# A change to a kernel

A Trainium2 kernel in raw Bass. Each change is traced through the code before it is run; then its result is given, and at the end why.

## The inputs

From the reference program:

~~~python
D_MODEL = 1024
BATCH = 1
SEQ = 1024
DEPTH = 1
DEC_BATCH = 8
DEC_SEQ = 1
PAST_LEN = 8192
PAGE_SIZE = 128
HEAD_DIM = 64
D_MIX = D_MODEL
N_Q_HEADS = 8
N_KV_HEADS = 2
Q_PER_KV = N_Q_HEADS // N_KV_HEADS
D_ATTN = N_Q_HEADS * HEAD_DIM
D_KV = N_KV_HEADS * HEAD_DIM
D_CONV = D_MIX - D_ATTN
WINDOW = 128
ATT_BLOCK = 128
CONV_WIDTH = 31
CONV_STATE = CONV_WIDTH - 1
D_IN = D_ATTN + 2 * D_KV + 2 * D_CONV
N_KEYS = 128
N_EXPERTS = N_KEYS * N_KEYS
PEER_HEADS = 8
PEER_TOPK = 16
D_KEY = 256
D_HALF = D_KEY // 2
PEER_CHUNK = 256
D_PLE = 256
EPS = 1e-6
NEG = -1e30
kernel_name = 'hymba_conformer_swa_peer_step'
_drawn_inputs = setup_inputs
def setup_inputs(seed: int = 0) -> dict:
    key = jax.random.key(seed)
    ks = jax.random.split(key, 26)
    nrm = lambda k, shape, s: s * jax.random.normal(k, shape, jnp.float32)
    L = DEPTH
    return {
        'x_prompt': nrm(ks[0], (BATCH, SEQ, D_MODEL), 1.0),
        'x_sample': nrm(ks[1], (DEC_BATCH, DEC_SEQ, D_MODEL), 1.0),
        'cache_k': nrm(ks[2], (L, DEC_BATCH, WINDOW, N_KV_HEADS, HEAD_DIM), 1.0),
        'cache_v': nrm(ks[3], (L, DEC_BATCH, WINDOW, N_KV_HEADS, HEAD_DIM), 1.0),
        'state_conv': nrm(ks[4], (L, DEC_BATCH, CONV_STATE, D_CONV), 0.5),
        'p_prompt': nrm(ks[5], (L, BATCH, SEQ, D_PLE), 1.0),
        'p_sample': nrm(ks[6], (L, DEC_BATCH, DEC_SEQ, D_PLE), 1.0),
        'norm_mix': 1.0 + nrm(ks[7], (L, D_MODEL), 0.01),
        'w_in': nrm(ks[8], (L, D_MODEL, D_IN), D_MODEL ** -0.5),
        'q_gain': 1.0 + nrm(ks[9], (L, HEAD_DIM), 0.01),
        'k_gain': 1.0 + nrm(ks[10], (L, HEAD_DIM), 0.01),
        'attn_sinks': nrm(ks[11], (L, N_Q_HEADS), 0.5),
        'conv_dw_w': nrm(ks[12], (L, CONV_WIDTH, D_CONV), CONV_WIDTH ** -0.5),
        'conv_dw_b': nrm(ks[13], (L, D_CONV), 0.01),
        'conv_ln_g': 1.0 + nrm(ks[14], (L, D_CONV), 0.01),
        'conv_ln_b': nrm(ks[15], (L, D_CONV), 0.01),
        'w_out': nrm(ks[16], (L, D_MIX, D_MODEL), D_MIX ** -0.5),
        'norm_ffn': 1.0 + nrm(ks[17], (L, D_MODEL), 0.01),
        'peer_wq': nrm(ks[18], (L, D_MODEL, PEER_HEADS * D_KEY), D_MODEL ** -0.5),
        'peer_sub_keys': nrm(ks[19], (L, 2, N_KEYS, D_HALF), D_HALF ** -0.5),
        'peer_u': nrm(ks[20], (L, N_EXPERTS, D_MODEL), D_MODEL ** -0.5),
        'peer_v': nrm(ks[21], (L, N_EXPERTS, D_MODEL), PEER_HEADS ** -0.5),
        'norm_ple': 1.0 + nrm(ks[22], (L, D_MODEL), 0.01),
        'w_ple_proj': nrm(ks[23], (L, D_PLE, D_MODEL), D_PLE ** -0.5),
        'w_ple_gate': nrm(ks[24], (L, D_MODEL, D_MODEL), D_MODEL ** -0.5),
    }
def setup_inputs(seed=0):
    import zlib
    import numpy as np
    out = dict(_drawn_inputs(seed))
    spreads = {}
    factors = {'norm_mix': 4.67,
     'q_gain': 8.0,
     'k_gain': 5.15,
     'conv_dw_b': 3.571,
     'conv_ln_g': 21.601,
     'conv_ln_b': 18.775,
     'norm_ffn': 12.784,
     'norm_ple': 200.0,
     'attn_sinks': 33.562}
    for name, (base, spread) in spreads.items():
        noise = np.random.default_rng([zlib.crc32(name.encode()), seed]).standard_normal(out[name].shape)
        drawn = base * np.exp(spread * noise) if base else spread * noise
        out[name] = __import__('jax').numpy.asarray(drawn.astype(out[name].dtype))
    for name, factor in factors.items():
        out[name] = (out[name] * factor).astype(out[name].dtype)
    return out
~~~

## The kernel

This version passes the check below. Parts that the changes do not touch are left out, as marked.

~~~python
import concourse.bass as bass
from concourse import mybir
from contextlib import ExitStack
F32 = mybir.dt.float32
U32 = mybir.dt.uint32
ALU = mybir.AluOpType
ACT = mybir.ActivationFunctionType
AX = mybir.AxisListType
P = 128
D = 1024
KD = D // P
SEQ = 1024
NT = SEQ // P
NB = 8
HEADS, KV, HD = 8, 2, 64
# ... lines 16 to 19 left out
TAPS = 31
# ... lines 21 to 23 left out
WIN = 2 * P
SKEYS = P + 1
# ... lines 26 to 28 left out
ARENA = 52900
BANK = 512
PH = 8
TOPK = 16
NKEY = 128
CHOICES = PH * TOPK
DPLE = 256
RING = 8
PAIRS = CHOICES // (2 * RING)
# ... lines 38 to 45 left out
class Chain:
    def __init__(self, eng, sem, base=0):
        self.eng, self.sem, self.base, self.n = eng, sem, base, 0
    def link(self, ins):
        self.n += 1
        ins.then_inc(self.sem, 1)
        self.eng.wait_ge(self.sem, self.base + self.n)
def carve(arena, start):
    at = [start]
    def take(*shape):
        size = 1
        for s in shape:
            size *= s
        view = arena[:, at[0]:at[0] + size]
        at[0] += size
        if len(shape) == 2:
            view = view.rearrange("p (a b) -> p a b", b=shape[1])
        elif len(shape) == 3:
            view = view.rearrange("p (a b c) -> p a b c", b=shape[1], c=shape[2])
        return view
    take.at = at
# ... lines 67 to 69 left out
def hymba_step(nc, x_prompt, x_sample, cache_k, cache_v, state_conv, p_prompt, p_sample, norm_mix, w_in,
# ... lines 71 to 74 left out
    with ExitStack() as ctx:
        def sb(name, shape, dt=F32):
            return ctx.enter_context(nc.sbuf_tensor(name, shape, dt))
        ident = sb("ident", [P, P])
        eps = sb("eps", [P, 1])
        norm_cols = sb("norm_cols", [P, 2, KD])
        arena = sb("arena", [P, ARENA])
        ahead = carve(arena, 0)
# ... lines 83 to 104 stand in the diff
        ZB = ctx.enter_context(nc.psum_tensor("ZB", [P, 4 * BANK], F32))
        TB = ctx.enter_context(nc.psum_tensor("TB", [P, 4 * BANK], F32))
        take = carve(arena, 0)
# ... lines 108 to 110 left out
        x_res = take(D)
        xn = take(D)
        hT = take(KD, P)
# ... lines 114 to 121 left out
        bias = take(HEADS, WIN)
# ... lines 123 to 125 left out
        mixedT = take(KD, P)
# ... lines 127 to 131 left out
        norm_rows = take(P)
# ... lines 133 to 142 left out
        take.at[0] = s_take.at[0]
# ... lines 144 to 146 left out
        keysT = bias.rearrange("p a b -> p (a b)")[:, 0:NB * SKEYS].rearrange("p (b k) -> p b k", k=SKEYS)
# ... lines 148 to 154 left out
        top, ntop, esink = stat[:, 33:41], stat[:, 41:49], stat[:, 49:57]
# ... lines 156 to 159 left out
        const_made, const_in, out_w_in = sem("const_made"), sem("const_in"), sem("w_out_in")
# ... lines 161 to 163 left out
        x_landed, res_landed, x1_stored = sem("x_landed"), sem("x_res_landed"), sem("x1_stored")
# ... lines 165 to 169 left out
        p_ready, pT_ready, pT_copied, att_ready, att_copied = sem("probs_ready"), sem("probsT_ready"), sem("probsT_copied"), sem("att_ready"), sem("att_copied")
        conv_done, c_ready, cvar_ready, crms_ready = sem("conv_done"), sem("conv_tok_ready"), sem("conv_var_ready"), sem("conv_rms_ready")
        ln_ready, lnT_ready, cy_ready, mix_ready, o_ready, x1_ready = (sem(n) for n in ("ln_ready", "lnT_ready", "conv_affine_ready", "mixed_ready", "w_out_ready", "x1_ready"))
# ... lines 173 to 175 left out
        act_step, dve_step, act_on, dve_on, pool_on = sem("act_step"), sem("dve_step"), sem("act_on"), sem("dve_on"), sem("pool_on")
# ... lines 177 to 183 left out
        def hold(eng, carrier, s, value):
            eng.wait_ge(s, value)
            eng.sem_inc(carrier, 1)
        block = ctx.enter_context(nc.Block())
        @block.sync
        def _(sp):
# ... lines 190 to 204 left out
            for b in range(NB):
                sp.dma_start(sink_rows[b * HEADS:(b + 1) * HEADS, :],
                             attn_sinks[0].rearrange("(h o) -> h o", o=1)).then_inc(const_in, 16)
# ... lines 208 to 210 left out
                             w_out[kv * GROUP * HD:(kv + 1) * GROUP * HD, :].rearrange("(i d) n -> d i n", d=HD)
                             ).then_inc(out_w_in, 16)
# ... lines 213 to 219 stand in the diff
            sp.dma_start(new_conv_sample[0, :, 0:HIST - 1, :], state_conv[:, 1:HIST, :]).then_inc(copied_over, 16)
            def swap_residual(t):
                sp.wait_ge(x1_ready, t)
                sp.dma_start(x1[bass.ds(t - 1, 1), :, :].rearrange("o p d -> (o p) d"), x_res).then_inc(x1_stored, 16)
                sp.wait_ge(x1_stored, t * 16)
                sp.dma_start(x_res, x_prompt[0, bass.ds(t * P, P), :]).then_inc(res_landed, 16)
            load_x(2)
# ... lines 227 to 232 stand in the diff
            sp.wait_ge(qk_ready, NT)
            sp.dma_start(new_k_prompt[0, 0].rearrange("w h d -> w (h d)"), qk[:, QW:QW + KW]).then_inc(tail_stored, 16)
            sp.wait_ge(v_ready, NT)
            sp.dma_start(new_v_prompt[0, 0].rearrange("w h d -> w (h d)"), vwin[:, 1, :]).then_inc(tail_stored, 16)
            sp.wait_ge(glu_ready, NT)
            sp.dma_start(new_conv_prompt[0, 0], glu[P - HIST:P, :]).then_inc(tail_stored, 16)
# ... lines 239 to 309 left out
        def _(act):
# ... lines 311 to 342 left out
            def prompt_tile(t, next_rows, norm_rows):
                steps = Chain(act, act_step, t * A_STEPS + A_FIRST)
                act.wait_ge(m_ready, t + 1)
                for h in range(HEADS):
                    steps.link(nc.scalar.activation(probs[:, h, :], probs[:, h, :], ACT.Exp, bias=ntop[:, h:h + 1],
                                                    accum_out=den[:, h:h + 1]))
# ... lines 349 to 377 left out
            t, R, rows = NT, NB, HEADS * NB
# ... lines 379 to 384 left out
            for kv in range(KV):
                half = slice(kv * HD, (kv + 1) * HD)
# ... lines 387 to 403 left out
            nc.scalar.activation(new_T[0:NB, 0:rows], TB[0:NB, 2 * BANK:2 * BANK + rows], ACT.Copy).then_inc(pT_copied, 1)
            act.wait_ge(att_ready, t + 1)
            for kv in range(KV):
                half = slice(kv * HD, (kv + 1) * HD)
                last = nc.scalar.activation(mixedT[half, 0:GROUP, 0:NB],
                                            TB[half, 3 * BANK:3 * BANK + rows].rearrange("p (b h) -> p h b", h=HEADS)
                                            [:, kv * GROUP:(kv + 1) * GROUP, :], ACT.Copy)
# ... lines 411 to 416 stand in the diff
        @block.vector
        def _(dve):
            def x_norm(t, R, steps):
                dve.wait_ge(squared, t + 1)
                steps.link(nc.vector.reciprocal(rstd[0:R, :], rms[0:R, :]))
                nc.vector.tensor_scalar(xn[0:R, :], x_in[0:R, :], rstd[0:R, :], None, ALU.mult).then_inc(xn_ready, 1)
# ... lines 423 to 451 left out
            def conv_norm(t, R, steps):
# ... lines 453 to 457 left out
                steps.link(nc.vector.reciprocal(rstd_c[0:R, :], rms_c[0:R, :]))
                nc.vector.tensor_scalar(xn[0:R, 0:CONV], TB[0:R, BANK:2 * BANK], mv[0:R, 0:1], rstd_c[0:R, :], ALU.subtract,
                                        ALU.mult).then_inc(ln_ready, 1)
# ... lines 461 to 470 stand in the diff
                    if j == 0:
                        last = nc.vector.tensor_scalar(acc[:, c, :], src, w, chan[:, c, TAPS:TAPS + 1], ALU.mult, ALU.add)
# ... lines 473 to 524 left out
            dve.wait_ge(const_made, 3)
# ... lines 526 to 528 left out
                prompt_tile(t, P, P)
            prompt_tile(NT - 2, P, NB)
# ... lines 531 to 537 stand in the diff
            steps.link(nc.vector.scalar_tensor_tensor(out=s_probs, in0=TB[0:rows, 0:SKEYS], scalar=HD ** -0.5,
                                                      in1=sbias[0:rows, 0:SKEYS], op0=ALU.mult, op1=ALU.add))
# ... lines 540 to 542 left out
            nc.vector.tensor_scalar(ntop[0:rows, 0:1], top[0:rows, 0:1], -1.0, None, ALU.mult).then_inc(m_ready, 1)
# ... lines 544 to 546 left out
            TT(acc[:, :, 0:NB], acc[:, :, 0:NB], chan[:, :, TAPS:TAPS + 1].to_broadcast([P, CT, NB]), ALU.add).then_inc(conv_done, 1)
            dve.wait_ge(e_ready, t + 1)
            steps.link(TT(den[0:rows, 0:1], den[0:rows, 0:1], esink[0:rows, 0:1], ALU.add))
            steps.link(nc.vector.reciprocal(rden[0:rows, 0:1], den[0:rows, 0:1]))
# ... lines 551 to 558 stand in the diff
                return nc.tensor.transpose(out, src, ident[0:rows, 0:rows])
            def x_transposes(t, R, beside=None):
                if beside is not None:
                    pe.wait_ge(gluT_copied, beside + 1)
                pe.wait_ge(xn_ready, t + 1)
                for k in range(KD):
                    last = transpose(ZB[:, k * P:k * P + R], xn[0:R, k * P:(k + 1) * P], R)
                last.then_inc(xT_ready, 1)
# ... lines 567 to 583 left out
            def scores(t):
                pe.wait_ge(qk_copied, t + 1)
                for h in range(HEADS):
                    kv, i = divmod(h, GROUP)
                    half = slice(kv * HD, (kv + 1) * HD)
                    last = nc.tensor.matmul(TB[:, h * WIN:(h + 1) * WIN], qT[half, i, :], kwin[half, :], start=True, stop=True)
                last.then_inc(s_ready, 1)
            def conv_norm(t, R):
# ... lines 592 to 595 left out
                last.then_inc(c_ready, 1)
                pe.wait_ge(ln_ready, t + 1)
# ... lines 598 to 607 stand in the diff
            pe.wait_ge(rows_in, 6 * 16)
            for c in range(CT):
                transpose(TB[:, c * P:c * P + TAPS + 3], chan_rows[0:TAPS + 3, c * P:(c + 1) * P], TAPS + 3)
            transpose(TB[:, BANK:BANK + 2 * KD], norm_rows[0:2 * KD, :], 2 * KD).then_inc(cols_T, 1)
            pe.wait_ge(cols_made, 2)
            def prompt_tile(t, next_rows, norm_rows, first=False):
# ... lines 614 to 625 left out
                for h in range(HEADS):
                    kv, i = divmod(h, GROUP)
                    half = slice(kv * HD, (kv + 1) * HD)
# ... lines 629 to 632 left out
                project(next_rows, (3,)).then_inc(z_ready, 1)
                conv_norm(t, P)
                pe.wait_ge(att_copied, t + 1)
# ... lines 636 to 648 stand in the diff
            pe.wait_ge(hT_ready, 1)
            for k in range(KD):
# ... lines 651 to 662 left out
            t, rows = NT, HEADS * NB
            pe.wait_ge(samples_in, 4 * 16)
            pe.wait_ge(new_glu_taken, 1)
# ... lines 666 to 682 stand in the diff
            pe.wait_ge(pT_copied, t + 1)
            out = TB[:, 3 * BANK:3 * BANK + rows]
            nc.tensor.matmul(out, vwin[0:NB, 1, :], new_T[0:NB, 0:rows], start=True, stop=False)
            for b in range(NB):
# ... lines 687 to 701 stand in the diff
        QB = ctx.enter_context(nc.psum_tensor("QB", [P, 4 * BANK], F32))
        TP = ctx.enter_context(nc.psum_tensor("TP", [P, 2 * BANK], F32))
# ... lines 704 to 710 stand in the diff
        gatesT = take(NB)
        dots8, gelu8, w8 = take(NB), take(NB), take(NB)
        dots16 = take(2 * RING)
        dots = take(CHOICES)
        sums = take(PH)
        idx = take(2, RING).bitcast(U32)
# ... lines 717 to 736 stand in the diff
        top_i = take(2 * PH, TOPK).bitcast(U32)
        top_f = take(2 * PH, TOPK)
        best = take(PH, TOPK)
        best_i = take(PH, TOPK).bitcast(U32)
        part_i = take(CHOICES).bitcast(U32)
        part = take(CHOICES)
# ... lines 743 to 749 stand in the diff
        assert take.at[0] <= AHEAD, take.at[0]
        wq = [wq_main[:, k, :] for k in range(KD - 1)] + [wq_last]
        h_bc = wq_main.rearrange("p k n -> p (k n)")[:, 0:NB * D].rearrange("p (n d) -> p n d", d=D)
# ... lines 753 to 765 stand in the diff
        landed = [sem(f"rows_landed{i}") for i in range(RING)]
# ... lines 767 to 769 left out
        h3T_ready, h3T_copied, pT_ready, pT_copied = sem("h3T_ready"), sem("h3T_copied"), sem("pT_ready"), sem("pT_copied")
# ... lines 771 to 780 stand in the diff
        def mixed_slot(turn, i, vp, vd):
# ... lines 782 to 786 left out
        def _(sp):
            def load_rank(q):
                sp.wait_ge(h_copied, q)
                sp.dma_start(xq, x1[bass.ds(q, 1), :, :].rearrange("o p d -> (o p) d")).then_inc(xq_landed, 16)
            def load_finish(f, first=False):
# ... lines 792 to 794 left out
                sp.dma_start(xf, x1[bass.ds(f, 1), :, :].rearrange("o p d -> (o p) d")).then_inc(xf_landed, 16)
                sp.dma_start(p_rows, p_prompt[0, bass.ds(f * P, P), :]).then_inc(p_landed, 16)
# ... lines 797 to 808 stand in the diff
                load_finish(t)
            sp.wait_ge(hn_ready, NT + 1)
            sp.dma_start(h_dram, xq[0:NB, :]).then_inc(s_stored, 16)
            sp.wait_ge(q_ready, NT + 1)
            sp.wait_ge(s_stored, 16)
            for n in range(NB):
                sp.dma_start(h_bc[:, n, :], h_dram[n].partition_broadcast(P)).then_inc(hbc_landed, 16)
# ... lines 816 to 832 left out
        def _(pool):
# ... lines 834 to 842 left out
            def gather_pair(pair, table, number, freed):
                for half in range(2):
                    nc.gpsimd.tensor_copy(idx[:, half, :], current[:, bass.ds((2 * pair + half) * RING, RING)]
                                          ).then_inc(idx_copied, 1)
                    hold(pool, pool_on, idx_copied, number + half + 1)
                    for i in range(RING):
                        if freed(half, i) is not None:
# ... lines 850 to 858 stand in the diff
                    return u_used, u + turn * RING + i + 1
# ... lines 860 to 862 left out
                    return mixed_slot(turn, i, vp, vd)
# ... lines 864 to 870 stand in the diff
                with pool.Fori(1, PE_PAIRS) as pair:
                    gather_pair(pair, peer_v, n + 2 * pair, lambda half, i: v_freed(2 * pair + half - 1, i))
# ... lines 873 to 888 left out
        def _(act):
            def rank_norm(q):
                steps = Chain(act, act_q, q * ACT_Q)
                hold(act, act_on, xq_landed, (q + 1) * 16)
                steps.link(nc.scalar.activation(q_flat[:, 0:D], xq, ACT.Square, accum_out=ssq))
                nc.scalar.activation(rms, ssq, ACT.Sqrt, bias=eps[:, :], scale=1.0 / D).then_inc(xq_rms, 1)
                assert steps.n == ACT_Q
            def rank(q):
                act.wait_ge(hnT_ready, q + 1)
                nc.scalar.activation(hT, TP[:, :].rearrange("p (k t) -> p k t", t=P), ACT.Copy).then_inc(hT_copied, 1)
                act.wait_ge(q_ready, q + 1)
                nc.scalar.activation(q_flat, QB[:, :], ACT.Copy).then_inc(q_copied, 1)
                act.wait_ge(sc_ready, q + 1)
                nc.scalar.activation(scores.rearrange("p a b -> p (a b)"), QB[:, :], ACT.Copy).then_inc(sc_copied, 1)
# ... lines 903 to 917 left out
            def diagonal(t, count, slot, choice, first):
                if not first:
                    hold(act, act_on, vp_used, t * PE_STEPS + count - DIAGS + 1)
                nc.scalar.activation(diag[:, slot, :], ident[:, :], ACT.Copy,
                                     scale=weights[:, bass.ds(choice, 1)]).then_inc(diag_ready, 1)
            def tile(t, first):
# ... lines 924 to 935 left out
                with act.Fori(PE_PAIRS, PAIRS) as pair:
                    for half in range(2):
                        for i in range(PE_SLOTS):
# ... lines 939 to 948 stand in the diff
                tile(t, False)
            finish(NT - 1, P)
            act.wait_ge(u_used, NT * CHOICES + NB)
            nc.scalar.activation(gelu8, dots8, ACT.Gelu).then_inc(gelu_ready, 1)
            finish(NT, NB)
        DVE_Q, DVE_F, DVE_K, DVE_W = 1, 2, 21, 3
        TT = nc.vector.tensor_tensor
        @block.vector
        def _(dve):
            def normalise(q):
                steps = Chain(dve, dve_q, q * DVE_Q)
                dve.wait_ge(xq_rms, q + 1)
                steps.link(nc.vector.reciprocal(rstd, rms))
                nc.vector.scalar_tensor_tensor(out=xq, in0=xq, scalar=rstd, in1=gain, op0=ALU.mult, op1=ALU.mult).then_inc(hn_ready, 1)
                assert steps.n == DVE_Q
            def take_h(q):
                hold(dve, dve_on, hn_ready, q + 1)
# ... lines 966 to 1014 stand in the diff
                    dve.wait_ge(landed[i], (t * 2 * CHOICES // RING + 2 * pair + s // RING + 1) * 16)
                    if s == 0 and not first:
                        dve.wait_ge(dots_copied, t * PAIRS + pair)
                    nc.vector.tensor_tensor_reduce(out=rows[:, i, :], in0=rows[:, i, :], in1=h, scale=1.0, scalar=0.0,
                                                   op0=ALU.mult, op1=ALU.add, accum_out=dots16[:, s:s + 1]).then_inc(u_used, 1)
# ... lines 1020 to 1055 left out
            def tile(t, first):
# ... lines 1057 to 1072 left out
                assert steps.n == DVE_W
                dve.wait_ge(gelu_ready, t + 1)
# ... lines 1075 to 1090 stand in the diff
            steps = Chain(dve, dve_w, NT * DVE_W)
            normalise_gates(NT, NB, steps).then_inc(g8_ready, 1)
# ... lines 1093 to 1104 left out
            TT(w_cols, eye8, w8.unsqueeze(2).to_broadcast([P, NB, NB]), ALU.mult).then_inc(cols_ready, 1)
# ... lines 1106 to 1108 left out
            finish_sum(NT, NB)
        @block.tensor
# ... lines 1111 to 1131 stand in the diff
                for k in range(2):
                    last = transpose(QB[:, k * P:k * P + R], p_rows[0:R, k * P:(k + 1) * P], R)
# ... lines 1134 to 1164 left out
            def tile(t, first):
# ... lines 1166 to 1171 left out
                with pe.Fori(1, PE_PAIRS) as pair:
                    add_pair(t, pair)
# ... lines 1174 to 1189 stand in the diff
            pe.wait_ge(cols_ready, 1)
            for n in range(NB):
                pe.wait_ge(landed[n], (NT * 2 * CHOICES // RING + 2) * 16)
# ... lines 1193 to 1218 left out
~~~

## The check

Each version is built for the chip and then run in the instruction-level simulator with its race detector on. The run must end, and the outputs must be finite and agree with the reference within bounds. A version can fail by a data race, a semaphore race, a deadlock, NaN or inf, wrong values, a read of memory that it has not written, or a refusal by the build. The simulator fills memory that was never written with NaN and refuses most reads of bytes that still belong to an earlier tile.

## Change 1, to the kernel above

~~~diff
--- before.py
+++ after.py
@@ -83,22 +83,34 @@
         wq_main = ahead(KD - 1, 2 * PH * P)
         main_end = ahead.at[0]
         ahead.at[0] = AHEAD
-        wq_last = ahead(2 * PH * P)
-        w_gate = ahead(KD, D)
-        wq_in, w_fin_in = ctx.enter_context(nc.semaphore("wq_in")), ctx.enter_context(nc.semaphore("w_finish_in"))
-        weights = (wq_main, wq_last, w_gate, wq_in, w_fin_in)
+        ranking = dict(
+            wq_main=wq_main,
+            wq_last=ahead(2 * PH * P),
+            xq=ahead(D),
+            gain=ahead(D),
+            key_rows=ahead(2, P),
+            keysT=ahead(2, NKEY),
+            hT=ahead(KD, P),
+            q_cand=ahead(2 * PH, P),
+            scores=ahead(2 * PH, NKEY),
+            current=ahead(CHOICES).bitcast(U32),
+            small=ahead(8))
+        for name in ("wq_in", "rank_rows_in", "xq_landed", "xq_rms", "hn_ready", "hnT_ready", "hT_copied", "keysT_ready",
+                     "keysT_copied", "act_rank_step", "dve_rank_step"):
+            ranking[name] = ctx.enter_context(nc.semaphore(name))
         x1 = nc.dram_tensor("x1", (NT + 1, P, D), F32, kind="Internal").ap()
         mixer(nc, ident, eps, norm_cols, arena, x1, x_prompt, x_sample, cache_k[0], cache_v[0], state_conv[0],
               norm_mix, w_in[0], q_gain, k_gain, attn_sinks, conv_dw_w[0], conv_dw_b, conv_ln_g, conv_ln_b,
               w_out[0], norm_ple, new_k_prompt, new_v_prompt, new_conv_prompt, new_k_sample, new_v_sample,
-              new_conv_sample, weights, peer_wq[0], w_ple_gate[0])
-        experts(nc, ident, eps, norm_cols, arena, main_end, ahead.at[0], x1, p_prompt[0], p_sample[0], norm_ffn,
-                peer_sub_keys[0], peer_u[0], peer_v[0], w_ple_proj[0], weights, y_prompt, y_sample)
+              new_conv_sample, ranking, norm_ffn, peer_wq[0], peer_sub_keys[0])
+        experts(nc, ident, eps, norm_cols, arena, main_end, ahead.at[0], x1, p_prompt[0], p_sample[0],
+                peer_u[0], peer_v[0], w_ple_proj[0], w_ple_gate[0], ranking, y_prompt, y_sample)
 def mixer(nc, ident, eps, norm_cols, arena, x1, x_prompt, x_sample, cache_k, cache_v, state_conv, norm_mix, w_in,
           q_gain, k_gain, attn_sinks, conv_dw_w, conv_dw_b, conv_ln_g, conv_ln_b, w_out, norm_ple,
-          new_k_prompt, new_v_prompt, new_conv_prompt, new_k_sample, new_v_sample, new_conv_sample, weights,
-          peer_wq, w_ple_gate):
-    wq_main, wq_last, w_gate, wq_in, w_fin_in = weights
+          new_k_prompt, new_v_prompt, new_conv_prompt, new_k_sample, new_v_sample, new_conv_sample, ranking,
+          norm_ffn, peer_wq, sub_keys):
+    wq_main, wq_last, wq_in = ranking["wq_main"], ranking["wq_last"], ranking["wq_in"]
+    xq, small = ranking["xq"], ranking["small"]
     with ExitStack() as ctx:
         def sem(name):
             return ctx.enter_context(nc.semaphore(name))
@@ -213,7 +225,8 @@
             sp.dma_start(wout_w[:, GROUP:KD, :], w_out[QW:D, :].rearrange("(k p) n -> p k n", p=P)).then_inc(out_w_in, 16)
             sp.dma_start(x_res, x_prompt[0, 0:P, :]).then_inc(res_landed, 16)
             sp.dma_start(wq_last, peer_wq[(KD - 1) * P:D, :]).then_inc(wq_in, 16)
-            sp.dma_start(w_gate, w_ple_gate.rearrange("(k p) n -> p k n", p=P)).then_inc(w_fin_in, 16)
+            sp.dma_start(ranking["gain"], norm_ffn[0].partition_broadcast(P)).then_inc(ranking["rank_rows_in"], 16)
+            sp.dma_start(ranking["key_rows"], sub_keys.rearrange("s k d -> k s d")).then_inc(ranking["rank_rows_in"], 16)
             for b in range(NB):
                 sp.dma_start(new_k_sample[0, b, 0:P - 1], cache_k[b, 1:P]).then_inc(copied_over, 16)
                 sp.dma_start(new_v_sample[0, b, 0:P - 1], cache_v[b, 1:P]).then_inc(copied_over, 16)
@@ -227,6 +240,8 @@
             with sp.Fori(1, NT - 2) as t:
                 load_x(t + 2)
                 swap_residual(t)
+            sp.wait_ge(x1_stored, 16)
+            sp.dma_start(xq, x1[0]).then_inc(ranking["xq_landed"], 16)
             sp.wait_ge(xn_ready, NT)
             sp.dma_start(x_in[0:NB, :], x_sample[:, 0, :]).then_inc(x_landed, 16)
             swap_residual(NT - 2)
@@ -411,6 +426,15 @@
             last.then_inc(att_copied, 1)
             conv_rms(t, R)
             conv_affine(t, R)
+            act.wait_ge(ranking["xq_landed"], 16)
+            Chain(act, ranking["act_rank_step"]).link(nc.scalar.activation(
+                ranking["q_cand"].rearrange("p a b -> p (a b)")[:, 0:D], xq, ACT.Square, accum_out=small[:, 0:1]))
+            nc.scalar.activation(small[:, 1:2], small[:, 0:1], ACT.Sqrt, bias=eps[:, :], scale=1.0 / D).then_inc(ranking["xq_rms"], 1)
+            act.wait_ge(ranking["hnT_ready"], 1)
+            nc.scalar.activation(ranking["hT"], TB[:, 0:D].rearrange("p (k t) -> p k t", t=P), ACT.Copy).then_inc(ranking["hT_copied"], 1)
+            act.wait_ge(ranking["keysT_ready"], 1)
+            nc.scalar.activation(ranking["keysT"], TB[:, 3 * BANK:3 * BANK + 2 * P].rearrange("p (s k) -> p s k", s=2),
+                                 ACT.Copy).then_inc(ranking["keysT_copied"], 1)
         FIRST_TAPS, EARLY_TAPS = 7, 7
         D_FIRST, D_STEPS = 4 + FIRST_TAPS, 42
         TT = nc.vector.tensor_tensor
@@ -461,10 +485,10 @@
             def silu(t, R):
                 dve.wait_ge(cy_ready, t + 1)
                 TT(mixedT[:, GROUP:KD, 0:R], conv_y[:, :, 0:R], conv_s[:, :, 0:R], ALU.mult).then_inc(mix_ready, 1)
-            def residual(t, R):
+            def residual(t, R, bank=2):
                 dve.wait_ge(o_ready, t + 1)
                 dve.wait_ge(res_landed, (t + 1) * 16)
-                TT(x_res[0:R, :], ZB[0:R, 2 * BANK:4 * BANK], x_res[0:R, :], ALU.add).then_inc(x1_ready, 1)
+                TT(x_res[0:R, :], ZB[0:R, bank * BANK:(bank + 2) * BANK], x_res[0:R, :], ALU.add).then_inc(x1_ready, 1)
             def conv_tap(j):
                 for c in range(CT):
                     src, w = gluT[:, c, j:j + P], chan[:, c, j:j + 1]
@@ -531,7 +555,6 @@
             prompt_tile(NT - 1, NB, 0)
             t, R, rows = NT, NB, HEADS * NB
             steps = Chain(dve, dve_step, t * D_STEPS + D_FIRST - 1 - FIRST_TAPS)
-            residual(t - 1, P)
             dve.wait_ge(s_ready, t + 1)
             dve.wait_ge(sbias_in, NB * 16)
             s0 = sink_rows[0:rows, :]
@@ -551,8 +574,14 @@
             steps.link(nc.vector.tensor_scalar(s_probs, s_probs, rden[0:rows, 0:1], None, ALU.mult))
             nc.vector.tensor_scalar(new_rows[0:rows, 0:NB], own[0:rows, :], s_probs[:, P:P + 1], None, ALU.mult).then_inc(p_ready, 1)
             conv_norm(t, R, steps)
+            residual(t - 1, P)
             silu(t, R)
-            residual(t, R)
+            dve.wait_ge(ranking["xq_rms"], 1)
+            dve.wait_ge(ranking["rank_rows_in"], 2 * 16)
+            Chain(dve, ranking["dve_rank_step"]).link(nc.vector.reciprocal(small[:, 2:3], small[:, 1:2]))
+            nc.vector.scalar_tensor_tensor(out=xq, in0=xq, scalar=small[:, 2:3], in1=ranking["gain"], op0=ALU.mult,
+                                           op1=ALU.mult).then_inc(ranking["hn_ready"], 1)
+            residual(t, R, bank=0)
         @block.tensor
         def _(pe):
             def transpose(out, src, rows):
@@ -598,10 +627,10 @@
                 for c in range(CT):
                     last = transpose(TB[:, 2 * BANK + c * P:2 * BANK + c * P + R], xn[0:R, c * P:(c + 1) * P], R)
                 last.then_inc(lnT_ready, 1)
-            def mixed_out(t, R, part, banks=(0, 1)):
+            def mixed_out(t, R, part, banks=(0, 1), first_bank=2):
                 for c in banks:
                     for k in range(part * GROUP, (part + 1) * GROUP):
-                        last = nc.tensor.matmul(ZB[0:R, (2 + c) * BANK:(3 + c) * BANK], mixedT[:, k, 0:R],
+                        last = nc.tensor.matmul(ZB[0:R, (first_bank + c) * BANK:(first_bank + c + 1) * BANK], mixedT[:, k, 0:R],
                                                 wout_w[:, k, c * BANK:(c + 1) * BANK], start=(k == 0), stop=(k == KD - 1))
                 return last
             pe.wait_ge(const_made, 1)
@@ -636,13 +665,13 @@
                 heads_and_glu(t + 1, next_rows)
                 if first:
                     pe.wait_ge(out_w_in, 3 * 16)
+                if not norm_rows:
+                    return
                 mixed_out(t, P, 0, banks=(0,))
-                if next_rows == P:
-                    pe.wait_ge(cy_ready, t + 1)
-                    scores(t + 1)
+                pe.wait_ge(cy_ready, t + 1)
+                scores(t + 1)
                 mixed_out(t, P, 0, banks=(1,))
-                if norm_rows:
-                    x_transposes(t + 2, norm_rows, beside=t + 1)
+                x_transposes(t + 2, norm_rows, beside=t + 1)
                 pe.wait_ge(mix_ready, t + 1)
                 mixed_out(t, P, 1).then_inc(o_ready, 1)
             x_transposes(0, P)
@@ -666,17 +695,21 @@
             for b in range(NB):
                 last = transpose(ZB[:, b * P:(b + 1) * P], k_rows[:, b, :], P)
             last.then_inc(kT_ready, 1)
+            pe.wait_ge(cy_ready, t)
             for g in range(2):
                 for c in range(CT):
                     at = 2 * BANK + (g * CT + c) * P
                     last = transpose(TB[:, at:at + 4 * HIST], st_rows[0:4 * HIST, g, c * P:(c + 1) * P], 4 * HIST)
             last.then_inc(stT_ready, 1)
+            mixed_out(t - 1, P, 0)
             pe.wait_ge(kT_copied, 1)
             pe.wait_ge(hist_ready, 1)
             for b in range(NB):
                 last = nc.tensor.matmul(TB[0:rows, 0:SKEYS], q_blocks[:, b * rows:(b + 1) * rows], keysT[:, b, :],
                                         start=(b == 0), stop=(b == NB - 1))
             last.then_inc(s_ready, 1)
+            pe.wait_ge(mix_ready, t)
+            mixed_out(t - 1, P, 1).then_inc(o_ready, 1)
             pe.wait_ge(p_ready, t + 1)
             transpose(TB[:, BANK:BANK + rows], s_probs[:, 0:P], rows)
             transpose(TB[:, 2 * BANK:2 * BANK + rows], new_rows[0:rows, :], rows).then_inc(pT_ready, 1)
@@ -687,15 +720,26 @@
                 cols = slice(b * HEADS, (b + 1) * HEADS)
                 last = nc.tensor.matmul(out[:, cols], v_rows[:, b, :], s_probsT[:, cols], start=False, stop=(b == NB - 1))
             last.then_inc(att_ready, 1)
+            pe.wait_ge(att_copied, t + 1)
+            pe.wait_ge(ranking["rank_rows_in"], 2 * 16)
+            for s in range(2):
+                last = transpose(TB[:, 3 * BANK + s * P:3 * BANK + (s + 1) * P], ranking["key_rows"][:, s, :], P)
+            last.then_inc(ranking["keysT_ready"], 1)
             conv_norm(t, NB)
-            pe.wait_ge(att_copied, t + 1)
-            pe.wait_ge(x1_ready, t)
-            mixed_out(t, NB, 0)
+            mixed_out(t, NB, 0, first_bank=0)
             pe.wait_ge(mix_ready, t + 1)
-            mixed_out(t, NB, 1).then_inc(o_ready, 1)
-def experts(nc, ident, eps, norm_cols, arena, main_end, ahead_end, x1, p_prompt, p_sample, norm_ffn, sub_keys,
-            peer_u, peer_v, w_ple_proj, weights, y_prompt, y_sample):
-    wq_main, wq_last, w_gate, wq_in, w_fin_in = weights
+            mixed_out(t, NB, 1, first_bank=0).then_inc(o_ready, 1)
+            pe.wait_ge(ranking["hn_ready"], 1)
+            for k in range(KD):
+                last = transpose(TB[:, k * P:(k + 1) * P], xq[:, k * P:(k + 1) * P], P)
+            last.then_inc(ranking["hnT_ready"], 1)
+def experts(nc, ident, eps, norm_cols, arena, main_end, ahead_end, x1, p_prompt, p_sample, peer_u, peer_v,
+            w_ple_proj, w_ple_gate, ranking, y_prompt, y_sample):
+    wq_main, wq_last, wq_in = ranking["wq_main"], ranking["wq_last"], ranking["wq_in"]
+    xq, gain, keysT, hT, q_cand, scores, current, small = (ranking[n] for n in (
+        "xq", "gain", "keysT", "hT", "q_cand", "scores", "current", "small"))
+    xq_landed, xq_rms, hn_ready, hnT_ready, hT_copied, act_q, dve_q = (ranking[n] for n in (
+        "xq_landed", "xq_rms", "hn_ready", "hnT_ready", "hT_copied", "act_rank_step", "dve_rank_step"))
     with ExitStack() as ctx:
         def sem(name):
             return ctx.enter_context(nc.semaphore(name))
@@ -704,7 +748,6 @@
         VA = ctx.enter_context(nc.psum_tensor("VA", [P, 2 * BANK], F32))
         take = carve(arena, ahead_end)
         iota16 = take(TOPK)
-        small = take(8)
         eye8 = take(NB, NB)
         w_cols = take(NB, NB)
         idxT = take(NB).bitcast(U32)
@@ -717,20 +760,14 @@
         assert take.at[0] <= ARENA, take.at[0]
         take = carve(arena, main_end)
         w_ple = take(DPLE // P, D)
+        w_gate = take(KD, D)
         rows = take(RING, D)
         diag = take(DIAGS, P)
-        xq = take(D)
         h = take(D)
         xf = take(D)
         h3 = take(D)
         ple = take(D)
-        hT = take(KD, P)
-        q_cand = take(2 * PH, P)
-        scores = take(2 * PH, NKEY)
         match = take(CHOICES, TOPK)
-        gain = take(D)
-        keysT = take(2, NKEY)
-        key_rows = take(2, P)
         p_rows = take(DPLE)
         pT = take(2, P)
         top = take(2 * PH, TOPK)
@@ -743,7 +780,6 @@
         first_key = take(CHOICES)
         second_key = take(CHOICES)
         chosen = take(CHOICES).bitcast(U32)
-        current = take(CHOICES).bitcast(U32)
         gelu = take(CHOICES)
         weights = take(CHOICES)
         gates = take(CHOICES)
@@ -753,13 +789,12 @@
         cand = q_cand.rearrange("p a b -> p (a b)").rearrange("p (h c) -> p h c", c=TOPK * TOPK)
         q_flat = q_cand.rearrange("p a b -> p (a b)")
         best_flat = best.rearrange("p h k -> p (h k)")
+        sc_flat = scores.rearrange("p a b -> p (a b)")
         ssq, rms, rstd, ssq2, rms2, rstd2 = (small[:, i:i + 1] for i in range(6))
         choice_dram = nc.dram_tensor("sample_choices", (NB, CHOICES), U32, kind="Internal").ap()
         gates_dram = nc.dram_tensor("sample_gates", (NB, CHOICES), F32, kind="Internal").ap()
         h_dram = nc.dram_tensor("sample_h", (NB, D), F32, kind="Internal").ap()
-        const_in, const_made = sem("b_const_in"), sem("b_const_made")
-        keysT_ready, keysT_copied = sem("keysT_ready"), sem("keysT_copied")
-        xq_landed, xq_rms, hn_ready, hnT_ready, hT_copied = sem("xq_landed"), sem("xq_rms"), sem("hn_ready"), sem("hnT_ready"), sem("hT_copied")
+        const_made, w_fin_in = sem("b_const_made"), sem("w_finish_in")
         q_ready, q_copied, sc_ready, sc_copied = sem("q_ready"), sem("q_copied"), sem("key_scores_ready"), sem("key_scores_copied")
         chosen_ready, chosen_taken, gate_shifted, gexp_ready = sem("chosen_ready"), sem("chosen_taken"), sem("gate_shifted"), sem("gate_exp_ready")
         h_copied, idx_copied = sem("h_copied"), sem("idx_copied")
@@ -771,10 +806,12 @@
         fin_ready, fin_copied, y_ready, y_stored = sem("finish_products_ready"), sem("finish_copied"), sem("y_ready"), sem("y_stored")
         s_stored, hbc_landed, idxT_landed, gT_landed = (sem(n) for n in ("sample_scratch_stored", "sample_h_landed", "sample_idx_landed", "sample_gates_landed"))
         g8_ready, cols_ready = sem("sample_gates_ready"), sem("weight_cols_ready")
-        act_q, act_f, dve_q, dve_f, dve_k, dve_w, dve_on, act_on, pool_on = (sem(n) for n in (
-            "act_rank_step", "act_finish_step", "dve_rank_step", "dve_finish_step", "dve_choose_step", "dve_weigh_step",
+        act_f, dve_f, dve_k, dve_w, dve_on, act_on, pool_on = (sem(n) for n in (
+            "act_finish_step", "dve_finish_step", "dve_choose_step", "dve_weigh_step",
             "b_dve_on", "b_act_on", "b_pool_on"))
         pool_step = sem("b_pool_step")
+        half_q_ready, half_q_copied, half_sc_ready, half_sc_copied, half_chosen, half_taken = (sem(n) for n in (
+            "first_q_ready", "first_q_copied", "first_scores_ready", "first_scores_copied", "first_chosen", "first_chosen_taken"))
         def hold(eng, carrier, s, value):
             eng.wait_ge(s, value)
             eng.sem_inc(carrier, 1)
@@ -797,12 +834,10 @@
             def store(f):
                 sp.wait_ge(y_ready, f + 1)
                 sp.dma_start(y_prompt[0, bass.ds(f * P, P), :], xf).then_inc(y_stored, 16)
-            sp.dma_start(xq, x1[0]).then_inc(xq_landed, 16)
-            sp.dma_start(gain, norm_ffn[0].partition_broadcast(P)).then_inc(const_in, 16)
-            sp.dma_start(key_rows, sub_keys.rearrange("s k d -> k s d")).then_inc(const_in, 16)
             sp.dma_start(w_ple, w_ple_proj.rearrange("(k p) n -> p k n", p=P)).then_inc(w_fin_in, 16)
             load_rank(1)
             load_finish(0, first=True)
+            sp.dma_start(w_gate, w_ple_gate.rearrange("(k p) n -> p k n", p=P)).then_inc(w_fin_in, 16)
             with sp.Fori(1, NT) as t:
                 load_rank(t + 1)
                 store(t - 1)
@@ -850,9 +885,15 @@
                             hold(pool, pool_on, *freed(half, i))
                         gather(table, i, idx[:, half, i:i + 1])
             def tile(t, first):
-                hold(pool, pool_on, chosen_ready, t + 1)
-                nc.gpsimd.tensor_copy(current, chosen).then_inc(chosen_taken, 1)
-                hold(pool, pool_on, chosen_taken, t + 1)
+                half = CHOICES // 2
+                if first:
+                    pool.wait_ge(half_chosen, 1)
+                    nc.gpsimd.tensor_copy(current[:, 0:half], chosen[:, 0:half]).then_inc(half_taken, 1)
+                    pool.wait_ge(half_taken, 1)
+                else:
+                    hold(pool, pool_on, chosen_ready, t + 1)
+                    nc.gpsimd.tensor_copy(current, chosen).then_inc(chosen_taken, 1)
+                    hold(pool, pool_on, chosen_taken, t + 1)
                 u, vp, vd = t * CHOICES, t * PE_STEPS, t * DVE_STEPS
                 n = t * 2 * CHOICES // RING
                 def u_freed(turn, i):
@@ -864,7 +905,13 @@
                 def last_tile(i):
                     return None if first else mixed_slot(0, i, vp - PE_FIRST - PE_SLOTS, vd - DVE_SLOTS)
                 gather_pair(0, peer_u, n, lambda half, i: u_freed(0, i) if half else last_tile(i))
-                with pool.Fori(1, PAIRS) as pair:
+                if first:
+                    with pool.Fori(1, PAIRS // 2) as pair:
+                        gather_pair(pair, peer_u, n + 2 * pair, lambda half, i: u_freed(2 * pair + half - 1, i))
+                    pool.wait_ge(chosen_ready, 1)
+                    nc.gpsimd.tensor_copy(current[:, half:CHOICES], chosen[:, half:CHOICES]).then_inc(chosen_taken, 1)
+                    pool.wait_ge(chosen_taken, 1)
+                with pool.Fori(PAIRS // 2 if first else 1, PAIRS) as pair:
                     gather_pair(pair, peer_u, n + 2 * pair, lambda half, i: u_freed(2 * pair + half - 1, i))
                 n += CHOICES // RING
                 gather_pair(0, peer_v, n, lambda half, i: v_freed(0, i) if half else u_freed(2 * PAIRS - 1, i))
@@ -939,10 +986,14 @@
                             k = half * PE_SLOTS + i
                             diagonal(t, PE_FIRST + (pair - PE_PAIRS) * 2 * PE_SLOTS + k, k % DIAGS, (2 * pair + half) * RING + i, False)
                 exponentials(t + 1)
-            act.wait_ge(keysT_ready, 1)
-            nc.scalar.activation(keysT, TP[:, 0:2 * P].rearrange("p (s k) -> p s k", s=2), ACT.Copy).then_inc(keysT_copied, 1)
-            rank_norm(0)
-            rank(0)
+            act.wait_ge(half_q_ready, 1)
+            nc.scalar.activation(q_flat[:, 0:D], QB[:, 0:D], ACT.Copy).then_inc(half_q_copied, 1)
+            act.wait_ge(half_sc_ready, 1)
+            nc.scalar.activation(sc_flat[:, 0:D], QB[:, 0:D], ACT.Copy).then_inc(half_sc_copied, 1)
+            act.wait_ge(q_ready, 1)
+            nc.scalar.activation(q_flat[:, D:2 * D], QB[:, D:2 * D], ACT.Copy).then_inc(q_copied, 1)
+            act.wait_ge(sc_ready, 1)
+            nc.scalar.activation(sc_flat[:, D:2 * D], QB[:, D:2 * D], ACT.Copy).then_inc(sc_copied, 1)
             exponentials(0)
             tile(0, True)
             with act.Fori(1, NT) as t:
@@ -966,49 +1017,50 @@
                 dve.wait_ge(hnT_ready, q + 1)
                 nc.vector.tensor_copy(h, xq).then_inc(h_copied, 1)
                 hold(dve, dve_on, h_copied, q + 1)
-            def choose(q, first):
-                steps = Chain(dve, dve_k, q * DVE_K)
+            def choose(q, h0, h1, steps):
+                heads, n_heads = slice(h0, h1), h1 - h0
+                lists, picks = slice(2 * h0, 2 * h1), slice(h0 * TOPK, h1 * TOPK)
                 def step(ins):
                     steps.link(ins)
                     dve.sem_inc(dve_on, 1)
-                def best16(values, n, out, out_i, lists):
+                def best16(values, out, out_i, which):
                     for half in range(2):
                         part8 = slice(8 * half, 8 * half + 8)
-                        for m in range(lists):
+                        for m in range(which.start, which.stop):
                             last = nc.vector.max(out[:, m, part8], values[:, m, :])
                         step(last)
-                        for m in range(lists):
+                        for m in range(which.start, which.stop):
                             last = nc.vector.max_index(out_i[:, m, part8], out[:, m, part8], values[:, m, :])
                         step(last)
                         if half == 0:
-                            for m in range(lists):
+                            for m in range(which.start, which.stop):
                                 last = nc.vector.match_replace(values[:, m, :], out[:, m, part8], values[:, m, :], -3.0e38)
                             step(last)
-                hold(dve, dve_on, sc_copied, q + 1)
-                best16(scores, NKEY, top, top_i, 2 * PH)
-                nc.vector.tensor_copy(top_f, top_i)
-                pairs = cand.rearrange("p h (i j) -> p h i j", j=TOPK)
-                halves = top.rearrange("p (h s) k -> p h s k", s=2)
-                step(TT(pairs, halves[:, :, 0, :].unsqueeze(3).to_broadcast([P, PH, TOPK, TOPK]),
-                        halves[:, :, 1, :].unsqueeze(2).to_broadcast([P, PH, TOPK, TOPK]), ALU.add))
-                best16(cand, TOPK * TOPK, best, best_i, PH)
-                keys = top_f.rearrange("p (h s) k -> p h s k", s=2)
-                flat_i = best_i.rearrange("p h k -> p (h k)")
+                best16(scores, top, top_i, lists)
+                nc.vector.tensor_copy(top_f[:, lists, :], top_i[:, lists, :])
+                pairs = cand[:, heads, :].rearrange("p h (i j) -> p h i j", j=TOPK)
+                halves = top[:, lists, :].rearrange("p (h s) k -> p h s k", s=2)
+                step(TT(pairs, halves[:, :, 0, :].unsqueeze(3).to_broadcast([P, n_heads, TOPK, TOPK]),
+                        halves[:, :, 1, :].unsqueeze(2).to_broadcast([P, n_heads, TOPK, TOPK]), ALU.add))
+                best16(cand, best, best_i, heads)
+                keys = top_f[:, lists, :].rearrange("p (h s) k -> p h s k", s=2)
+                flat_i = best_i.rearrange("p h k -> p (h k)")[:, picks]
                 for s, (op, arg, number) in enumerate(((ALU.logical_shift_right, 4, first_key), (ALU.bitwise_and, 15, second_key))):
-                    steps.link(nc.vector.tensor_scalar(part_i, flat_i, arg, None, op))
-                    steps.link(nc.vector.tensor_copy(part, part_i))
-                    steps.link(TT(match, part.unsqueeze(2).to_broadcast([P, CHOICES, TOPK]),
-                                  iota16.unsqueeze(1).to_broadcast([P, CHOICES, TOPK]), ALU.is_equal))
-                    by_head = match.rearrange("p (h k) i -> p h k i", k=TOPK)
-                    steps.link(TT(by_head, by_head, keys[:, :, s, :].unsqueeze(2).to_broadcast([P, PH, TOPK, TOPK]), ALU.mult))
-                    steps.link(nc.vector.tensor_reduce(number, match, AX.X, ALU.add))
-                if not first:
+                    steps.link(nc.vector.tensor_scalar(part_i[:, picks], flat_i, arg, None, op))
+                    steps.link(nc.vector.tensor_copy(part[:, picks], part_i[:, picks]))
+                    steps.link(TT(match[:, picks, :], part[:, picks].unsqueeze(2).to_broadcast([P, n_heads * TOPK, TOPK]),
+                                  iota16.unsqueeze(1).to_broadcast([P, n_heads * TOPK, TOPK]), ALU.is_equal))
+                    by_head = match[:, picks, :].rearrange("p (h k) i -> p h k i", k=TOPK)
+                    steps.link(TT(by_head, by_head, keys[:, :, s, :].unsqueeze(2).to_broadcast([P, n_heads, TOPK, TOPK]), ALU.mult))
+                    steps.link(nc.vector.tensor_reduce(number[:, picks], match[:, picks, :], AX.X, ALU.add))
+                if n_heads == PH:
                     dve.wait_ge(chosen_taken, q)
-                nc.vector.scalar_tensor_tensor(out=chosen, in0=first_key, scalar=float(NKEY), in1=second_key,
-                                               op0=ALU.mult, op1=ALU.add).then_inc(chosen_ready, 1)
+                assert steps.n == DVE_K, steps.n
+                return nc.vector.scalar_tensor_tensor(out=chosen[:, picks], in0=first_key[:, picks], scalar=float(NKEY),
+                                                      in1=second_key[:, picks], op0=ALU.mult, op1=ALU.add)
+            def shift_gates():
                 TT(gates.rearrange("p (h k) -> p h k", k=TOPK), best, best[:, :, 0:1].to_broadcast([P, PH, TOPK]),
                    ALU.subtract).then_inc(gate_shifted, 1)
-                assert steps.n == DVE_K, steps.n
             def dot_pair(t, pair, first):
                 for s in range(2 * RING):
                     i = s % RING
@@ -1075,16 +1127,20 @@
                 TT(weights, gates, gelu, ALU.mult).then_inc(weights_ready, 1)
                 take_h(t + 1)
                 hold(dve, dve_on, weights_ready, t + 1)
-                choose(t + 1, False)
+                hold(dve, dve_on, sc_copied, t + 2)
+                choose(t + 1, 0, PH, Chain(dve, dve_k, (t + 2) * DVE_K)).then_inc(chosen_ready, 1)
+                shift_gates()
                 dve.wait_ge(xf_landed, (t + 1) * 16)
                 add_pair(t, PE_PAIRS, first)
                 with dve.Fori(PE_PAIRS + 1, PAIRS) as pair:
                     add_pair(t, pair, False)
-            dve.wait_ge(const_in, 2 * 16)
             dve.wait_ge(const_made, 2)
-            normalise(0)
             take_h(0)
-            choose(0, True)
+            dve.wait_ge(half_sc_copied, 1)
+            choose(0, 0, PH // 2, Chain(dve, dve_k)).then_inc(half_chosen, 1)
+            dve.wait_ge(sc_copied, 1)
+            choose(0, PH // 2, PH, Chain(dve, dve_k, DVE_K)).then_inc(chosen_ready, 1)
+            shift_gates()
             tile(0, True)
             with dve.Fori(1, NT) as t:
                 tile(t, False)
@@ -1111,21 +1167,25 @@
         def _(pe):
             def transpose(out, src, rows_):
                 return nc.tensor.transpose(out, src, ident[0:rows_, 0:rows_])
+            def queries(halves):
+                for m in halves:
+                    for k in range(KD):
+                        last = nc.tensor.matmul(QB[:, m * P:(m + 1) * P], wq[k][:, m * P:(m + 1) * P], hT[:, k, :],
+                                                start=(k == 0), stop=(k == KD - 1))
+                return last
+            def key_scores(halves):
+                for m in halves:
+                    last = nc.tensor.matmul(QB[:, m * P:(m + 1) * P], q_cand[:, m, :], keysT[:, m % 2, :], start=True, stop=True)
+                return last
             def rank(q):
                 pe.wait_ge(hn_ready, q + 1)
                 for k in range(KD):
                     last = transpose(TP[:, k * P:(k + 1) * P], xq[:, k * P:(k + 1) * P], P)
                 last.then_inc(hnT_ready, 1)
                 pe.wait_ge(hT_copied, q + 1)
-                for m in range(2 * PH):
-                    for k in range(KD):
-                        last = nc.tensor.matmul(QB[:, m * P:(m + 1) * P], wq[k][:, m * P:(m + 1) * P], hT[:, k, :],
-                                                start=(k == 0), stop=(k == KD - 1))
-                last.then_inc(q_ready, 1)
+                queries(range(2 * PH)).then_inc(q_ready, 1)
                 pe.wait_ge(q_copied, q + 1)
-                for m in range(2 * PH):
-                    last = nc.tensor.matmul(QB[:, m * P:(m + 1) * P], q_cand[:, m, :], keysT[:, m % 2, :], start=True, stop=True)
-                last.then_inc(sc_ready, 1)
+                key_scores(range(2 * PH)).then_inc(sc_ready, 1)
             def finish(f, R):
                 pe.wait_ge(p_landed, (f + 1) * 16)
                 pe.wait_ge(sc_copied, f + 2 if R == P else NT + 1)
@@ -1174,16 +1234,19 @@
                 with pe.Fori(PE_PAIRS, PAIRS - 1) as pair:
                     add_mixed_pair(t, pair)
                 add_mixed_pair(t, PAIRS - 1, stop=True)
-            pe.wait_ge(const_in, 2 * 16)
-            for s in range(2):
-                last = transpose(TP[:, s * P:(s + 1) * P], key_rows[:, s, :], P)
-            last.then_inc(keysT_ready, 1)
-            pe.wait_ge(keysT_copied, 1)
+            pe.wait_ge(ranking["keysT_copied"], 1)
             pe.wait_ge(wq_in, KD * 16)
-            pe.wait_ge(w_fin_in, 2 * 16)
-            rank(0)
+            pe.wait_ge(hT_copied, 1)
+            queries(range(PH)).then_inc(half_q_ready, 1)
+            queries(range(PH, PH + 2))
+            pe.wait_ge(half_q_copied, 1)
+            key_scores(range(PH)).then_inc(half_sc_ready, 1)
+            queries(range(PH + 2, 2 * PH)).then_inc(q_ready, 1)
+            pe.wait_ge(q_copied, 1)
+            key_scores(range(PH, 2 * PH)).then_inc(sc_ready, 1)
             pe.wait_ge(sc_copied, 1)
             tile(0, True)
+            pe.wait_ge(w_fin_in, 2 * 16)
             with pe.Fori(1, NT) as t:
                 tile(t, False)
             finish(NT - 1, P)
~~~

### Trace

1. Hunks in order.
   - Allocation: `w_gate` leaves the ahead region. `xq`, `gain`, `key_rows`, `keysT`, `hT`, `q_cand`, `scores`, `current`, `small` and ten semaphores enter it.
   - Mixer SP: loads gain and key rows (`rank_rows_in`), then `x1[0]` into `xq`.
   - Mixer ACT: square, sqrt, and copies of TB banks 0-1 and 3.
   - Mixer DVE: `residual(t-1)` moves after `conv_norm`, a `bank` argument appears, `xq` is normalised.
   - Mixer PE: the last prompt `mixed_out` moves among the sample work, the sample product goes to ZB banks 0-1, key and h transposes are added.
   - Experts: tiles, semaphores and SP loads change. Pool copies choices in halves, ACT copies QB in halves, `choose` takes a head range, PE splits `rank(0)`, and the `w_fin_in` wait moves.

2. Space. The old ahead part was 2048+8192 = 10240 words. The new one is 2048+1024+1024+256+256+1024+2048+2048+128+8 = 9864, so it shrinks by 376. The small experts region also loses 8.
   The main region gains 8192 and loses 1024+1024+2048+2048+1024+256+256+128 = 7808, net +384. Its end is 14336 + 27136 + 128*DIAGS = 41472 + 128*DIAGS words. The old small region held 360 words, so the old assertion forces AHEAD <= 52900-10240-360 = 42300. DIAGS = 4 gives 41984 and 6 gives 42240, both below that cap; 8 gives 42496, above it. The lines defining DIAGS and AHEAD are left out, so this remains a risk rather than a finding.

3. `xq` load. Is `x1[0]` stored before it is read? The loop ran `swap_residual(1)`, which waited `x1_stored` >= 16, and `sp.wait_ge(x1_stored, 16)` repeats that. The destination is ahead memory, like `wq_last`, which was already filled during the mixer. Closed.

4. Last prompt tile on PE. `prompt_tile(NT-1, NB, 0)` returns after `heads_and_glu`. Could the state transposes into TB banks 2-3 overwrite lnT, formerly protected by the `mix_ready` wait? `pe.wait_ge(cy_ready, t)` with t = 8 means that ACT has finished the affine step for tile 7. The transposed probabilities in bank 3 were released by `pT_copied` 8 inside the tile. Closed.

5. `mixed_out(t-1, P, 0)` opens groups in ZB banks 2-3. The key-score matmuls between the two parts write TB bank 0, so no `start` clears those groups' bits. Part 1 waits `mix_ready` 8, then increments `o_ready` to 8. Does sample attention overwrite `mixedT` too early? ACT writes it after `att_ready` 9, an increment on a later PE matmul; the Trainium skill's TensorE page says matmuls start and complete in program order. The sample `silu` needs `cy_ready` 9, later still.

6. Can the delayed residual meet `o_ready` 9 instead of 8? The ninth needs `mix_ready` 9, issued by `silu(t)` after `residual(t-1)`, so the wait is unambiguous. The sample product in ZB banks 0-1 starts while DVE may read banks 2-3: separate banks. The earlier k transposes in 0-1 were released by `kT_copied`. `residual(t, R, bank=0)` reads exactly where `first_bank=0` writes.

7. Could moving the residual form a cycle through SP? SP's wait for `x1_ready` 8 now needs the sample scores, softmax and `conv_norm`. Should SP issue a required sample load after that wait, the engines would block. Lines 239 to 309 are left out; the printed code shows no such load, and the doubt stays open. Within PE, ACT and DVE the order is acyclic: scores, p_ready, att_copied, c_ready, ln_ready, residual, silu, o_ready.

8. Key transposes go to TB bank 3 after `att_copied` 9. `conv_norm` uses banks 1 and 2 thereafter, so ACT can later copy bank 3 safely. Transposes of `xq` use banks 0-1. Bank 0's score reader ended before `p_ready`; bank 1's DVE reader ended at `ln_ready`, for which PE waited. ACT copies after `hnT_ready`, while the final DVE residual reads ZB.

9. Normalisation. ACT's square is linked before sqrt, and sqrt raises `xq_rms`. DVE waits for it and for `rank_rows_in` 32, the full sum of two DMAs. The reciprocal is linked before its use as a scalar. These shared semaphores stand at 1, and ranks q >= 1 use base q*1 and thresholds q+1. The counts match.

10. Experts PE and ACT. Queries m=0..7 fill QB banks 0-1 and m=8,9 bank 2, while ACT reads only 0-1. Scores 0..7 wait `half_q_copied`. While ACT copies them, PE finishes queries 10..15 in banks 2-3. `q_ready`, `q_copied`, `sc_ready` and `sc_copied` then reach 1 and cover the other half. Later ranks wait for 2 or more.

11. Does early `choose` damage queries? Its `cand` heads 0..3 are q_flat[0:1024], exactly queries 0..7. PE finished reading them before `half_sc_ready`, hence before `half_sc_copied`. ACT writes and PE reads q_flat[1024:2048] meanwhile. Lists 0..7 occupy scores[0:1024]. Disjoint.

12. Chain counts: `best16` makes 5 links, twice 10; pair addition 1; the two number loops 10. The total is 21 = DVE_K. Bases 0 and 21, then for tile(0) `(t + 2) * DVE_K` = 42, and 63 at t=1. No gap. `top_f` has no link of its own. Does the key product read it stale? Many DVE instructions, the link-waited pair addition first, intervene; the Trainium skill's VectorE page says a semaphore or an intervening op removes the same-engine staleness.

13. Pool. `half_chosen` releases choices 0..63. Pair 0 and the loop 1..3 read exactly 4*16 = 64. `chosen_ready` 1 then releases 64..127 before pairs 4..7. The next choice writes wait `chosen_taken` 1, issued after Pool waited `half_taken`, so both reads precede the overwrite. `shift_gates` runs after both halves of `best`.

14. Weight wait. Could `tile(0, True)` use `w_gate` before the moved wait? Part of tile is left out, but `finish(NT - 1, P)` follows the loop and SP's `store(t - 1)` begins at t=1, which places finish(0) in tile 1. The wait for 32 precedes that. SP loads `w_gate` in experts only, after the mixer has left that area. `load_rank(1)` ahead of it needs only `h_copied` 1, already independent of these weights.

15. Weighing. No printed line yields a race, an unwritten read or a wrong index. The riskiest new access is early `cand` reuse of `q_cand`, closed by `dve.wait_ge(half_sc_copied, 1)`. Open doubts are SP's hidden order around its wait for `x1_ready` 8 first and the main-region assertion second. The forecast is a pass.

Verdict before the run: it passes the check (chance of passing: 80 in 100).

### Result

The version passed the check.

## Why change 1 passed

A near version failed with a data race:

~~~text
RaceCondition: Single-core race (core 0)
WRITE(arena) without proper synchronization with prior op READ(arena) which is PE instruction #1164, but this WRITE is only synchronized with PE instructions through #1115. The current op is SDMA packets on SWDGE queue 0 (qPoolDynamic) engines 0,1,2,3,4,5,6,7,8,9,10,11,12,13,14,15 (#0 on engine 0).
Prior Instruction I-6226 :  PE Matmult wait:S[q_copied]>=1 out=[dt.float32@QB_set+1024:[[2048, 128], [1, 128]]] in=[dt.float32@arena_set+46488:[[52900, 128], [1, 128]], dt.float32@arena_set+24576:[[52900, 128], [1, 128]]] start_tensor_calc=True stop_tensor_calc=True tile_size=(128, 128) tile_position=(0, 0) 
[cut]
~~~

From that version to this one (the hunks that bear on the fault; one other is left out):

~~~diff
--- before.py
+++ after.py
@@ -791,6 +791,4 @@
         best_flat = best.rearrange("p h k -> p (h k)")
         sc_flat = scores.rearrange("p a b -> p (a b)")
-        q_second = rows[:, 0, :]
-        second_q = q_second.rearrange("p (m t) -> p m t", t=P)
         ssq, rms, rstd, ssq2, rms2, rstd2 = (small[:, i:i + 1] for i in range(6))
         choice_dram = nc.dram_tensor("sample_choices", (NB, CHOICES), U32, kind="Internal").ap()
@@ -994,5 +992,5 @@
             nc.scalar.activation(sc_flat[:, 0:D], QB[:, 0:D], ACT.Copy).then_inc(half_sc_copied, 1)
             act.wait_ge(q_ready, 1)
-            nc.scalar.activation(q_second, QB[:, D:2 * D], ACT.Copy).then_inc(q_copied, 1)
+            nc.scalar.activation(q_flat[:, D:2 * D], QB[:, D:2 * D], ACT.Copy).then_inc(q_copied, 1)
             act.wait_ge(sc_ready, 1)
             nc.scalar.activation(sc_flat[:, D:2 * D], QB[:, D:2 * D], ACT.Copy).then_inc(sc_copied, 1)
@@ -1176,8 +1174,7 @@
                                                 start=(k == 0), stop=(k == KD - 1))
                 return last
-            def key_scores(halves, source):
+            def key_scores(halves):
                 for m in halves:
-                    last = nc.tensor.matmul(QB[:, m * P:(m + 1) * P], source[:, m if source is q_cand else m - PH, :],
-                                            keysT[:, m % 2, :], start=True, stop=True)
+                    last = nc.tensor.matmul(QB[:, m * P:(m + 1) * P], q_cand[:, m, :], keysT[:, m % 2, :], start=True, stop=True)
                 return last
             def rank(q):
@@ -1244,8 +1241,8 @@
             queries(range(PH, PH + 2))
             pe.wait_ge(half_q_copied, 1)
-            key_scores(range(PH), q_cand).then_inc(half_sc_ready, 1)
+            key_scores(range(PH)).then_inc(half_sc_ready, 1)
             queries(range(PH + 2, 2 * PH)).then_inc(q_ready, 1)
             pe.wait_ge(q_copied, 1)
-            key_scores(range(PH, 2 * PH), second_q).then_inc(sc_ready, 1)
+            key_scores(range(PH, 2 * PH)).then_inc(sc_ready, 1)
             pe.wait_ge(sc_copied, 1)
             tile(0, True)
~~~

The easiest place to break is the second half of tile 0's queries. Pool now starts work after `pool.wait_ge(half_chosen, 1)`, and `gather_pair(0, peer_u, ...)` gets None from `last_tile` on the first tile, so its first eight gathers wait for no user of the `rows` ring. They may land while PE still scores heads 4 to 7.

`half_chosen` follows `half_sc_copied`, which covers PE only through `key_scores(range(PH)).then_inc(half_sc_ready, 1)`. The near version parked the second queries in `q_second = rows[:, 0, :]`. Its message shows PE #1164 reading `arena_set+24576`, which is 14336 + 2048 + 8192, the start of `rows`, and writing `QB_set+1024`, the block of m = 8. PE was known only through #1115. Queries 10 to 15 are 6*8 = 48 matmuls, so #1164 is the first second-half score and #1115 the last first-half one.

This version writes `q_flat[:, D:2 * D]`, outside the ring. Within `q_flat`, the early `choose(0, 0, PH // 2, ...)` rewrites only `cand` heads 0 to 3, q_flat[0:1024]; heads 4 to 7 wait for `dve.wait_ge(sc_copied, 1)`. The deciding rule comes from the message and the code: a DMA write must be ordered after the PE read of the same bytes.

On a chip. No chip run of this version is shown, and a pass in the simulator leaves that open.

The trace in hindsight. The forecast was right. Steps 10 and 11 decided it: they separate the two halves of `q_flat` and of QB. Step 13 checked Pool's choices but did not ask what its early gathers into `rows` could overwrite, which is the hazard the near run shows; step 15 ranked `cand` reuse first instead.

The sums 9864, 7808 and 360 and DVE_K = 21 recount correctly.

Step 7 (SP order) and step 2 (DIAGS, AHEAD) rested on left-out lines; the pass settles both: no hang and no failed assertion. If the near build has the same layout, `arena_set+46488` less 4352 gives AHEAD = 42136, likely. Step 14 rested on an unseen part of `tile`; the clean run settles it for the simulator.

To carry over. When a change lets a consumer start after half of a stage, list every buffer that consumer overwrites, including DMA ring slots, and check that the unfinished half of the stage neither reads nor writes there.
